# A change to a kernel

A Trainium2 kernel in raw Bass. Each change is traced through the code before it is run; then its result is given, and at the end why.

## The inputs

From the reference program:

~~~python
D_MODEL = 1024
BATCH = 1
SEQ = 512
DEPTH = 1
GRID_W = 64
CTX_LEN = 256
N_HEADS = 4
D_KEY = D_MODEL // 2
D_VAL = D_MODEL
HEAD_K = D_KEY // N_HEADS
HEAD_V = D_VAL // N_HEADS
DECAY_RANK = 16
DECAY_TAU = 16.0
CHUNK = 64
D_CONV = D_MODEL
CONV_W = 3
D_FF = ((-(-8 * D_MODEL // 3)) + 255) // 256 * 256
EPS = 1e-6
IN_SPLITS = (D_KEY, D_KEY, D_VAL, D_VAL, 2 * DECAY_RANK, D_CONV, D_CONV, D_CONV, D_MODEL, D_MODEL)
N_IN = sum(IN_SPLITS)
DEPTH_2 = 2
D_CONV_2 = D_MODEL // 2
N_CONV_GROUPS = 4
CONV_WIDTH = 31
D_POOL = D_MODEL // 2
POOL_WINDOWS = (2, 4, 8, 16)
N_POOL_GROUPS = len(POOL_WINDOWS)
POOL_GROUP = D_POOL // N_POOL_GROUPS
HG_HEADS = 8
HG_DK = D_MODEL // HG_HEADS
HG_DV = HG_DK
D_HG = HG_HEADS * HG_DK
D_FF_2 = -(-8 * D_MODEL // (3 * 256)) * 256
N_EVEN = (DEPTH_2 + 1) // 2
N_ODD = DEPTH_2 // 2
_drawn_inputs = setup_inputs
def setup_inputs(seed=0):
    out = dict(first_inputs(seed))
    for name, value in second_inputs(seed + 1).items():
        if name != "x":
            out[name + "_2"] = value
    return out
def setup_inputs(seed=0):
    import zlib
    import numpy as np
    out = dict(_drawn_inputs(seed))
    spreads = {}
    factors = {'ctx': 2.906,
     'c_ctx': 4.319,
     'b_ada': 3.015,
     'g_mix': 4.414,
     'b_dec': 7.336,
     'g_head': 36.529,
     'g_ffn': 20.154,
     'cp_dw_b_2': 5.142,
     'cp_ln_b_2': 8.0,
     'hg_gn_g_2': 2.696}
    for name, (base, spread) in spreads.items():
        noise = np.random.default_rng([zlib.crc32(name.encode()), seed]).standard_normal(out[name].shape)
        drawn = base * np.exp(spread * noise) if base else spread * noise
        out[name] = __import__('jax').numpy.asarray(drawn.astype(out[name].dtype))
    for name, factor in factors.items():
        out[name] = (out[name] * factor).astype(out[name].dtype)
    return out
~~~

## The kernel

This version passes the check below. Parts that the changes do not touch are left out, as marked.

~~~python
from contextlib import ExitStack
import numpy as np
import concourse.bass as bass
import concourse.mybir as mybir
from concourse.alu_op_type import AluOpType as ALU
ACT = mybir.ActivationFunctionType
F32 = mybir.dt.float32
F32R = mybir.dt.float32r
U32 = mybir.dt.uint32
I32 = mybir.dt.int32
P = 128
D = 1024
KC = D // P
T = 512
CTX = 256
TC = T + CTX
TT, TTC = T // P, TC // P
CH = 64
NCH, NCHC = T // CH, TC // CH
# ... lines 20 to 22 left out
HG = 8
# ... lines 24 to 30 left out
LEVELS = [32, 16, 8, 4, 2, 1]
# ... lines 32 to 45 left out
Q_CPI, Q_CPO, Q_HG, Q_HGO = 41, 44, 65, 73
Q_END = 94
KB = 1024
SBUF_AT = 16512
def at_index(t, i):
    if isinstance(i, int):
        return t[:, i]
    return t[:, bass.ds(i, 1)].squeeze(1)
# ... lines 54 to 58 left out
def build(nc, dram):
    ctx = ExitStack()
    with ctx:
# ... lines 62 to 67 left out
        ident = at("ident", [P, P], F32, 49.5)
# ... lines 69 to 72 left out
        level_mask = at("level_mask", [P, len(LEVELS), P], F32, 55872 / KB)
# ... lines 74 to 84 left out
        lb = at("lb", [P, HG], F32, 60576 / KB)
        om_lb = at("om_lb", [P, HG], F32, 60608 / KB)
# ... lines 87 to 89 left out
        o_ss = at("o_ss", [P, TT], F32, 61024 / KB)
        o_rstd = at("o_rstd", [P, TT], F32, 61088 / KB)
# ... lines 92 to 154 left out
        r_hi, r_lo = at("r_hi", [P, KC, T], F32R, 108), at("r_lo", [P, KC, T], F32R, 124)
        hq, hk, hb, hg, hv = ([at(f"{n}{i}", [P, T], F32, 140 + 10 * i + 2 * m) for i in range(2)]
                              for m, n in enumerate(("hq", "hk", "hb", "hg", "hv")))
        hv_tok, hkd_tok = at("hv_tok", [P, TT, P], F32, 160), at("hkd_tok", [P, TT, P], F32, 162)
        hx = [at(f"hx{i}", [P, T], F32, 164 + 2 * i) for i in range(6)]
        hqb, hkd = at("hqb", [P, T], F32, 176), at("hkd", [P, T], F32, 178)
        hd = [at(f"hd{i}", [P, T], F32, 180 + 2 * i) for i in range(2)]
        he = [at(f"he{i}", [P, T], F32, 184 + 2 * i) for i in range(2)]
        hs = at("hs", [P, TT, P], F32, 188)
        hst = at("hst", [P, NCH, P], F32, 190)
        ho_tok = at("ho_tok", [P, TT, P], F32, 194)
        hsf = at("hsf", [P, T], F32, 196)
        hval = at("hval", [P, T], F32, 198)
        hlf = at("hlf", [P, T], F32, 200)
        hdec = at("hdec", [P, NCH], F32, 206)
        hsquares = at("hsquares", [P, T], F32, 202)
        ps = ctx.enter_context(nc.psum_tensor("ps", [P, 8, 512], F32))
# ... lines 172 to 178 left out
        S = Semaphores()
        raw_full, hi_done, lo_done, unit_done = ([S[f"{n}{s}"] for s in range(4)]
# ... lines 181 to 187 left out
        def wait_former(eng, sem, count):
            if not (isinstance(count, int) and count == 0):
                eng.wait_ge(sem, count)
# ... lines 191 to 388 left out
        def pe_unit(pe, bank, s, q, hi, lo, ready=None):
# ... lines 390 to 427 left out
        def pe_qkv(pe):
            def unit(u):
                s, q, bank = u % 4, u // 4, u % 2
# ... lines 431 to 453 left out
        def pe_gla(pe):
            pe.wait_ge(S["v_read"], 8)
            def turn_back(h, tok):
                pe.wait_ge(S["o_tok_ready"], 2 * h + 2)
                if tok is o_tok:
                    pe.wait_ge(S["z_log"], 6 * h + 7)
                    pe.wait_ge(S["decay_sum"], 10 * h + 11)
                for c in range(TT):
                    for half in range(2):
                        mm = pe.transpose(ps[:, 6 + half, c * P:(c + 1) * P],
                                          tok[c // 2][:, c % 2, half * P:(half + 1) * P], ident[:, :])
                mm.then_inc(S["oT_mm"], 1)
# ... lines 466 to 548 left out
        def pe_merge(pe):
            def merge(r, order=None):
                units = ((og_hi, og_lo, "og_lo"), (h1_hi, h1_lo, None), (y_hi, y_lo, "y_lo"), (h1_hi, h1_lo, None))
# ... lines 552 to 564 left out
        def pe_mix(pe):
            def output(s, k):
                return products(pe, ps[:, s, :], s, k, mg_hi[:, k, :], mg_lo[:, k, :], k == 0, k == KC - 1)
            for s in (0, 1):
                pe.wait_ge(lo_done[s], Q_MIX + 1)
# ... lines 570 to 574 left out
            for s in (0, 1):
                output(s, KC - 1).then_inc(unit_done[s], 1)
# ... lines 577 to 585 left out
        def pe_ffn(pe, e, h_base, resid_base, n_acc=None):
# ... lines 587 to 603 left out
            with pe.Fori(0, KC // 2) as m:
                for p in range(2):
# ... lines 606 to 609 left out
                    for s in range(4):
                        pe.wait_ge(lo_done[s], q + 1)
# ... lines 612 to 617 left out
        def pe_cp(pe):
# ... lines 619 to 644 left out
            def output(s, k):
                return products(pe, ps[:, s, :], s, k, cat_hi[:, k, :], cat_lo[:, k, :], k == CPC, k == CPC - 1)
            def pooled(s):
                pe.wait_ge(lo_done[s], Q_CPO + 1)
                pe.wait_ge(S["cat_lo_p"], CPC)
                for k in range(CPC, KC):
                    output(s, k)
# ... lines 652 to 656 left out
            for s in range(1, 4):
                pooled(s)
            for k in range(CPC):
                pe.wait_ge(S["cat_lo_a"], k + 1)
                for s in range(4):
                    mm = output(s, k)
                    if k == CPC - 1:
# ... lines 664 to 685 stand in the diff
                pe.wait_ge(S["hg_i_read"], g + 1)
                wait_former(pe, S["ho_tok_ready"], g)
                for c in range(TT):
# ... lines 689 to 704 stand in the diff
                wait_former(pe, S["hg_state"], 7 * g)
                for n in range(7):
# ... lines 707 to 719 stand in the diff
                mm.then_inc(S["ho_mm"], 1)
            pe_pair(pe, Q_HG, h_hi, h_lo, h_ready(pe, 32))
# ... lines 722 to 754 stand in the diff
        @block.tensor
        def _(pe):
            pe_start(pe)
            pe_qkv(pe)
            pe_gla(pe)
            pe_merge(pe)
            pe_mix(pe)
# ... lines 762 to 769 left out
        def act_hi(act, s, q, n=D):
            act.wait_ge(raw_full[s], 16 * (q + 1))
            wait_former(act, unit_done[s], q)
            act.activation(w_hi[s][:, 0:n], raw[s][:, 0:n], ACT.Copy).then_inc(hi_done[s], 1)
        def act_power(act, out, mean, sem, done, eps=eps, between=None):
            act.activation(out, mean, ACT.Ln, bias=eps[:, :]).then_inc(sem, 1)
            if between:
                between()
            act.wait_ge(sem, done + 1)
            act.activation(out, out, ACT.Exp, scale=-0.5).then_inc(sem, 1)
        def act_rstd(act, i, out, mean):
            act_power(act, out, mean, S["norm_rstd"], 2 * i)
        def act_start(act):
            act.wait_ge(S["dve_step"], 3)
            act.activation(lb_t[:, :], lb_t[:, :], ACT.Exp).then_inc(S["cond_ready"], 1)
            act.wait_ge(S["small_in"], 16)
            act.activation(cond[:, :, :], cond[:, :, :], ACT.Silu).then_inc(S["cond_ready"], 1)
            for i, (loaded, squared, cols) in enumerate((("x_in", "norm_sq", slice(0, T)), ("ctx_in", "ctx_sq", slice(T, TC)))):
                act.wait_ge(S[loaded], 16)
                for k in range(KC):
                    if k >= 2:
                        act.wait_ge(S["sq0_mm"], KC * i + k - 1)
                    act.activation(sq0[k % 2][:, cols], x_all[:, k, cols], ACT.Square, scale=ROOT).then_inc(S[squared], 1)
            act.wait_ge(S["dd_in"], 48)
            act.activation(dd_hi[:, :], dd_raw[:, :], ACT.Copy).then_inc(S["dd_hi"], 1)
# ... lines 795 to 802 left out
            for k in range(KC):
                act.wait_ge(S["x_normed"], k + 1)
                act.wait_ge(S["mod1_ready"], 2 * k + 2)
                for v, (cols, _) in enumerate(sides):
                    ins = act.activation(x_all[:, k, cols], x_all[:, k, cols], ACT.Identity, bias=mod1[:, k, v:v + 1],
# ... lines 808 to 810 left out
                for cols, hi in sides:
                    ins = act.activation(hi[:, k, :], x_all[:, k, cols], ACT.Copy)
                ins.then_inc(S["h_hi"], 1)
        def act_qkv(act):
            act.wait_ge(S["dd_mm"], 1)
            act.activation(dd_sb[:, 0:T], ps[0:32, 6, :], ACT.Copy).then_inc(S["qkv_lat_read"], 1)
            for u in range(16):
# ... lines 818 to 822 left out
                elif u < 8:
                    act.activation(k_sb[:, s, 0:T], ps[:, u % 2, :], ACT.Copy).then_inc(S["qkv_lat_read"], 1)
                else:
                    if u >= 10:
                        act.wait_ge(S["v_turned"], u - 9)
                    act.activation(vT[u % 2][:, 0:T], ps[:, u % 2, :], ACT.Copy).then_inc(S["qkv_lat_read"], 1)
                act_hi(act, s, q + 1)
        def act_gla(act):
            act.wait_ge(S["v_read"], 8)
            def decay_weights(h, d):
# ... lines 833 to 835 left out
                act.activation(b_dec_h[:, :], v_dyn("b_dec", h + 4 * d), ACT.Copy).then_inc(S["b_dec_copied"], 1)
                act.activation(w_up_h[:, :], at_index(w_up[:, d, :, :], h), ACT.Copy).then_inc(S["w_up_copied"], 1)
            def turned_back(h):
                act.wait_ge(S["oT_mm"], h + 1)
                act.activation(spare[:, 8:9], ones[:, 0:1], ACT.Copy)
                act.activation(at_index(v_sb, h)[:, 0:T], ps[:, 6, :], ACT.Copy).then_inc(S["oT_read_a"], 1)
            def head(h):
                for d in range(2):
# ... lines 844 to 852 left out
                    act.activation(t0[:, :], t0[:, :], ACT.Exp, scale=-1.0).then_inc(S["z_log"], 1)
# ... lines 854 to 858 left out
                    act.activation(k_dec[:, :], t1[:, :], ACT.Exp, scale=inv).then_inc(S["decay_exp"], 1)
                    act.wait_ge(S["decay_sum"], 5 * w + 5)
                    wait_former(act, S["kd_scores_mm"], 3 * w)
                    act.activation(q_mid[:, :], t0[:, 0:T], ACT.Exp, scale=inv).then_inc(S["decay_exp"], 1)
                    act.activation(k_mid[:, :], t0[:, 0:T], ACT.Exp, scale=-inv).then_inc(S["decay_exp"], 1)
                    wait_former(act, S["inter_mm"], 8 * w)
                    act.activation(q_dec[:, :], t2[:, 0:T], ACT.Exp, scale=inv).then_inc(S["decay_exp"], 1)
                    wait_former(act, S["state_step"], 11 * w)
                    act.activation(dec[:, :], t2[:, W_LAST[d]:TC:CH], ACT.Exp, scale=inv).then_inc(S["decay_exp"], 1)
# ... lines 868 to 870 left out
                    act.activation(cc_sb[:, :], ps[:, 0, :], ACT.Copy).then_inc(S["cc_read"], 1)
# ... lines 872 to 876 left out
                    act.activation(at_index(g_sb, w), ps[:, 3, :], ACT.Copy).then_inc(S["g_read"], 1)
# ... lines 878 to 890 left out
                for c in range(TT):
                    squares = t1[:, T:TC] if c == 3 else t2[:, c * HEAD_V:(c + 1) * HEAD_V]
                    act.activation(squares, ps[:, 4 + c // 2, (c % 2) * HEAD_V:(c % 2 + 1) * HEAD_V], ACT.Square,
                                   scale=1.0 / HEAD_V ** 0.5, accum_out=o_ss[:, c:c + 1]).then_inc(S["o_ss"], 1)
                act.wait_ge(S["o_ss"], 4 * h + 4)
# ... lines 896 to 902 left out
        def act_gated(act):
            for j in range(KC + 1):
# ... lines 905 to 908 left out
                if j >= 1:
                    act.wait_ge(S["og_val"], j)
                    act.activation(og_hi[:, j - 1, :], og_val[(j - 1) % 2][:, :], ACT.Copy).then_inc(S["og_hi"], 1)
            act.wait_ge(unit_done[1], Q_MERGE + 1)
            act.activation(sig_a[:, :], ps[:, 1, :], ACT.Sigmoid).then_inc(S["sig_a"], 1)
            for k in range(KC):
                if k == 4:
                    act_hi(act, 0, Q_MERGE + 1)
                act.activation(y_hi[:, k, :], y_sb[:, k, :], ACT.Copy).then_inc(S["y_hi"], 1)
        def act_merge(act):
            act.wait_ge(S["y_lo"], KC)
            def merge(r):
                q = r + Q_MERGE
                if not isinstance(r, int):
                    wait_former(act, S["merge_a"], r)
                    act.wait_ge(unit_done[1], q + 1)
                    act.activation(sig_a[:, :], ps[:, 1, :], ACT.Sigmoid).then_inc(S["sig_a"], 1)
# ... lines 926 to 929 left out
                act.activation(sig_b[:, :], ps[:, 3, :], ACT.Sigmoid).then_inc(S["sig_b"], 1)
# ... lines 931 to 936 left out
                act.activation(at_index(mg_hi, r), mrg_v[:, :], ACT.Copy).then_inc(S["mg_hi"], 1)
# ... lines 938 to 943 left out
        def act_high(act, n, gain):
            act.activation(h_hi[:, n, :], x[:, n, :], ACT.Copy, scale=gain).then_inc(S["h_hi"], 1)
        def act_resid(act, i, q0, resid_base, per_round, sizes, last=False, gain=None, twice=False):
# ... lines 947 to 964 left out
        def act_split(act, val_base, shift=None):
            for k in range(KC):
                act.wait_ge(S["h_val"], val_base + k + 1)
                if shift is None:
                    act.activation(h_hi[:, k, :], nv[k % 2][:, :], ACT.Copy).then_inc(S["h_hi"], 1)
# ... lines 970 to 973 left out
        def act_ffn(act, e, i, resid_base, last=False, gain=None, twice=False):
            def hidden(r):
                q = r + Q_FFI[e]
                for p in range(2):
# ... lines 978 to 987 left out
                    act.activation(at_index(gu_hi, 2 * r + p), fval[p][:, :], ACT.Copy).then_inc(S[f"ffn_hi{p}"], 1)
# ... lines 989 to 991 left out
            act_resid(act, i, Q_FFO[e], resid_base, 1, FFO_N, last, gain, twice)
        def act_cp(act):
            for r in range(2):
                q = r + Q_CPI
                for p in range(2):
                    act.wait_ge(S["cp_scaled"], 4 * r + 2 * p + 1)
                    act.activation(csg[p][:, :], csg[p][:, :], ACT.Sigmoid).then_inc(S[f"conv_sg{p}"], 1)
                    act_hi(act, 2 * p, q + 1)
                    act_hi(act, 2 * p + 1, q + 1)
            for s in range(4):
                act.wait_ge(unit_done[s], Q_CPI + 3)
                act.activation(u_sb[:, s, UPAD:], ps[:, s, :], ACT.Copy).then_inc(S["cp_u"], 1)
                act_hi(act, s, Q_CPO)
            for i in range(CONVW):
                if i >= 4:
                    act.wait_ge(S["tap_mm"], i - 3)
                act.activation(tap[i % 4][:, :], ident[:, :], ACT.Copy, scale=v_at("dw_w", 3 * CONVW + i))\
# ... lines 1009 to 1011 left out
            for g in range(CPC):
                act.wait_ge(S["pool_mm"], g + 1)
                act.activation(cat_hi[:, CPC + g, :], ps[:, g, :], ACT.Copy, scale=v_at("pool_scale", g))\
# ... lines 1015 to 1020 left out
            for g in range(CPC):
                act.wait_ge(S["ln_val"], g + 1)
                if g >= 2:
                    act.wait_ge(S["cat_lo_a"], g - 1)
                act.activation(lns[g % 2][:, :], lnv[g % 2][:, :], ACT.Silu, bias=v_at("ln_b", g)).then_inc(S["ln_silu"], 1)
                act.wait_ge(S["ln_silu"], g + 1)
                act.activation(cat_hi[:, g, :], lns[g % 2][:, :], ACT.Copy).then_inc(S["cat_hi_a"], 1)
        def act_hg(act):
# ... lines 1029 to 1043 stand in the diff
                        def part(t):
# ... lines 1045 to 1095 stand in the diff
            full = [D] * 4
            act_start(act)
            act_qkv(act)
            act_gla(act)
            act_gated(act)
            act_merge(act)
            act_resid(act, 1, Q_MIX, 0, 4, full)
# ... lines 1103 to 1106 left out
            act_power(act, rstd_xg[:, :], ps[:, 7, :], S["norm_rstd"], 4, eps_xg)
# ... lines 1108 to 1115 left out
            act_resid(act, 6, Q_HGO, 32, 4, full, gain=lambda k: v_at("norm_ffn", 8 + k))
            act_rms(act, 7)
            act_ffn(act, 2, 7, 40, last=True)
            act_rms(act, 8)
        def dve_start(dve):
            dve.wait_ge(S["vec_in"], 16)
            dve.tensor_tensor(lb[:, :], v_at("lb_logits", 0, HG), v_at("lb_logits", HG, HG), ALU.max).then_inc(S["dve_step"], 1)
            dve.wait_ge(S["dve_step"], 1)
            for i in range(2):
                dve.tensor_tensor(lb_t[:, i * HG:(i + 1) * HG], v_at("lb_logits", i * HG, HG), lb[:, :], ALU.subtract)\
# ... lines 1126 to 1129 left out
            dve.tensor_tensor(om_lb[:, :], lb_t[:, 0:HG], lb_t[:, HG:2 * HG], ALU.add).then_inc(S["dve_step"], 1)
            dve.wait_ge(S["dve_step"], 4)
            dve.reciprocal(om_lb[:, :], om_lb[:, :]).then_inc(S["dve_step"], 1)
            dve.wait_ge(S["dve_step"], 5)
            dve.tensor_tensor(lb[:, :], lb_t[:, HG:2 * HG], om_lb[:, :], ALU.mult).then_inc(S["dve_step"], 1)
            dve.wait_ge(S["dve_step"], 6)
            dve.tensor_scalar(om_lb[:, :], lb[:, :], -1.0, 1.0, ALU.mult, ALU.add).then_inc(S["dve_step"], 1)
# ... lines 1137 to 1140 left out
            def modulation(k):
                for i, n in enumerate((k, KC + k)):
# ... lines 1143 to 1146 left out
                    for v in range(2):
                        ins = dve.tensor_tensor_reduce(ada1_out[v][:, :], ada1_w[a % 4][:, :], cond[:, v, :], 1.0, 0.0,
                                                       ALU.mult, ALU.add, accum_out=mod1[:, n, v:v + 1])
# ... lines 1150 to 1152 left out
                dve.tensor_tensor(mod1[:, both, :], mod1[:, both, :], wide(vec[:, VEC["b_ada"]:VEC["b_ada"] + 16][:, both], 2),
                                  ALU.add).then_inc(S["mod1_ready"], 1)
# ... lines 1155 to 1186 left out
        def dve_gla(dve):
# ... lines 1188 to 1193 left out
            def turned_back(h):
                dve.wait_ge(S["oT_mm"], h + 1)
                dve.tensor_scalar(at_index(v_sb, h)[:, T:2 * T], ps[:, 7, :], 1.0, None, ALU.mult).then_inc(S["oT_read_d"], 1)
            def head(h):
                for d in range(2):
# ... lines 1199 to 1204 left out
                    dve.tensor_scalar(t1[:, :], z_ps[:, 0:TC], b_dec_h[:, :], 0.0, ALU.add, ALU.min).then_inc(S["decay_sum"], 1)
                    dve.wait_ge(S["decay_sum"], 5 * w + 1)
                    dve.wait_ge(S["z_log"], 3 * w + 3)
                    dve.tensor_tensor(t1[:, :], t1[:, :], t0[:, :], ALU.subtract).then_inc(S["decay_sum"], 1)
                    dve.wait_ge(S["decay_sum"], 5 * w + 2)
                    wait_former(dve, S["decay_exp"], 5 * w)
                    wait_former(dve, S["o_ss"], 4 * h)
# ... lines 1212 to 1223 left out
                    for i, (t, n, src) in enumerate(((k_dec, TC, k_sb), (q_mid, T, q_sb), (k_mid, T, k_sb),
                                                     (q_dec, T, q_sb))):
                        dve.wait_ge(S["decay_exp"], 5 * w + i + 1)
                        dve.tensor_tensor(t[:, :], t[:, :], at_index(src, h)[:, 0:n], ALU.mult).then_inc(S["decayed"], 1)
# ... lines 1228 to 1235 left out
                    dve.scalar_tensor_tensor(out=yr[:, :, 1:CH], in0=ur[:, :, 0:CH - 1], scalar=v_dyn("w_conv", w),
                                             in1=yr[:, :, 1:CH], op0=ALU.mult, op1=ALU.add).then_inc(S["conv3"], 1)
                    dve.wait_ge(S["conv3"], 5 * w + 3)
                    dve.scalar_tensor_tensor(out=yr[:, :, 0:CH - 1], in0=ur[:, :, 1:CH], scalar=v_dyn("w_conv", w + 16),
                                             in1=yr[:, :, 0:CH - 1], op0=ALU.mult, op1=ALU.add).then_inc(S["conv3"], 1)
# ... lines 1241 to 1246 left out
                    mask = causal[d][:, :].bitcast(U32).unsqueeze(1).broadcast_to([P, TT, P])
# ... lines 1248 to 1299 left out
        def dve_merge(dve):
            def merge(r):
# ... lines 1302 to 1312 left out
                dve.tensor_tensor(mrg_v[:, :], mrg_a[:, :], mrg_b[:, :], ALU.add).then_inc(S["merged"], 1)
# ... lines 1314 to 1329 left out
        def dve_low(dve, n, h_base, gain):
            dve.wait_ge(S["h_hi"], h_base + n + 1)
            dve.scalar_tensor_tensor(out=h_lo[:, n, :], in0=x[:, n, :], scalar=gain, in1=h_hi[:, n, :].bitcast(F32),
                                     op0=ALU.mult, op1=ALU.subtract).then_inc(S["h_lo"], 1)
        def dve_resid(dve, i, q0, resid_base, per_round, bank, gate=None, source=None, h_base=None, gain=None,
                      twice=False):
# ... lines 1336 to 1352 left out
        def dve_sums(dve, i, k):
            for j, total in enumerate((acc, acc2)):
# ... lines 1355 to 1357 left out
                dve.tensor_tensor(total[:, :], total[:, :], sq[j][:, :], ALU.add).then_inc(S["norm_acc"], 1)
# ... lines 1359 to 1383 left out
        def dve_ffn(dve, e, i, resid_base, gate=None, **norm):
            def hidden(r):
                q = r + Q_FFI[e]
                for p in range(2):
# ... lines 1388 to 1408 left out
                    dve.tensor_tensor(at_index(gu_lo, 2 * r + p), fval[p][:, :], at_index(gu_hi, 2 * r + p).bitcast(F32),
                                      ALU.subtract).then_inc(S[f"ffn_lo{p}"], 1)
# ... lines 1411 to 1414 left out
        def dve_cp(dve):
# ... lines 1416 to 1442 left out
            def convolve(first, last, *js):
                nonlocal taps
                for i in range(first, last):
                    for j in js:
                        src, w = a_sb[:, j, i:i + T], v_at("dw_w", j * CONVW + i)
                        if i == 0:
                            dve.wait_ge(S[f"conv_in{j % 2}"], j // 2 + 1)
                            ins = dve.tensor_scalar(cv[:, j, :], src, w, v_at("dw_b", j), ALU.mult, ALU.add)
                        else:
                            dve.wait_ge(S["conv_dve"], taps - len(js) + 1)
                            ins = dve.scalar_tensor_tensor(out=cv[:, j, :], in0=src, scalar=w, in1=cv[:, j, :],
                                                           op0=ALU.mult, op1=ALU.add)
# ... lines 1455 to 1469 left out
            for g in range(CPC):
                dve.wait_ge(S["cat_hi_p"], g + 1)
                dve.scalar_tensor_tensor(out=cat_lo[:, CPC + g, :], in0=ps[:, g, :], scalar=v_at("pool_scale", g),
                                         in1=cat_hi[:, CPC + g, :].bitcast(F32), op0=ALU.mult, op1=ALU.subtract)\
                   .then_inc(S["cat_lo_p"], 1)
            dve.wait_ge(S["ln_sum"], 1)
            for g in range(CPC):
                dve.scalar_tensor_tensor(out=cv[:, g, :], in0=ps[:, 5, :], scalar=-1.0 / (CPC * P), in1=cv[:, g, :],
                                         op0=ALU.mult, op1=ALU.add).then_inc(S["ln_centred"], 1)
            dve_rstd(dve, 4)
            for g in range(CPC):
                if g >= 2:
                    dve.wait_ge(S["ln_silu"], g - 1)
                dve.scalar_tensor_tensor(out=lnv[g % 2][:, :], in0=cv[:, g, :], scalar=v_at("ln_g", g), in1=rstd[:, :],
                                         op0=ALU.mult, op1=ALU.mult).then_inc(S["ln_val"], 1)
                dve.wait_ge(S["cat_hi_a"], g + 1)
# ... lines 1486 to 1492 stand in the diff
                dve.wait_ge(S["hb_ready"], g + 1)
                def difference(n):
                    wait_former(dve, S["hd_used"], 13 * g + max(2 * n - 3, 0))
                    if n == 0:
                        bc = b[:, :].rearrange("p (n c) -> p n c", c=CH)
                        dve.tensor_tensor(hd[0][:, :].rearrange("p (n c) -> p n c", c=CH), wide(b[:, CH - 1:T:CH], CH), bc,
                                          ALU.subtract).then_inc(S["hd_ready"], 1)
                    else:
                        m = LEVELS[n - 1]
                        bc = b[:, :].rearrange("p (n c) -> p n c", c=2 * m)
                        dve.tensor_tensor(hd[n % 2][:, :].rearrange("p (n c) -> p n c", c=2 * m), bc,
                                          wide(b[:, m - 1:T:2 * m], 2 * m), ALU.subtract).then_inc(S["hd_ready"], 1)
                difference(0)
# ... lines 1506 to 1515 stand in the diff
                        def part(t):
# ... lines 1517 to 1543 stand in the diff
                for l in range(7):
# ... lines 1545 to 1553 stand in the diff
                    kv = ps[:, 6 + n % 2, (n // 2) * P:(n // 2 + 1) * P]
                    if n == 0:
                        dve.tensor_copy(hst[:, 1, :], kv).then_inc(S["hg_state"], 1)
                    else:
# ... lines 1558 to 1563 stand in the diff
                                  ALU.mult).then_inc(S["ho_tok_ready"], 1)
            def dyn(w):
                return slice(w, w + 1) if isinstance(w, int) else bass.ds(w, 1)
            def v_dyn_or(name, g):
                return v_at(name, g) if isinstance(g, int) else v_dyn(name, g)
            dve.memset(hs[:, :, :], 0.0).then_inc(S["zeros"], 1)
            dve.wait_ge(S["zeros"], 7)
            dve.wait_ge(S["level_step"], 1 + 3 * len(LEVELS))
            forget(0, 0)
            gate(0, 0)
# ... lines 1574 to 1592 stand in the diff
        def _(dve):
            dve_start(dve)
            dve_qkv(dve)
            dve_gla(dve)
            dve_gated(dve)
            dve_merge(dve)
            dve.wait_ge(S["mod2_ready"], KC)
            dve.scalar_tensor_tensor(out=amp2[:, :], in0=mod2[:, 16:24], scalar=1.0, in1=v_at("g_ffn", 0, 8),
                                     op0=ALU.add, op1=ALU.mult).then_inc(S["dve_step"], 1)
# ... lines 1602 to 1614 left out
            dve_resid(dve, 6, Q_HGO, 32, 4, lambda n: n % 4, h_base=40, gain=lambda k: v_at("norm_ffn", 8 + k))
# ... lines 1616 to 1623 left out
def units(w):
    k, n = w.shape
    return np.ascontiguousarray(w.reshape(k // P, P, n // P, P).transpose(2, 1, 0, 3)).reshape(n // P, P, k)
def tokens_last(a):
    return np.ascontiguousarray(a.T.reshape(KC, P, -1).transpose(1, 0, 2))
def layouts(v):
    cols = {"b_ada": v["b_ada"][0], "g_mix": v["g_mix"][0], "b_dec": v["b_dec"][0],
# ... lines 1631 to 1634 left out
            "lb_logits": v["hg_lb_logits_2"], "gn_g": v["hg_gn_g_2"][0]}
    out = {"vectors": np.concatenate([columns(cols[n]) for n, _ in VEC_SIZES], axis=1)}
# ... lines 1637 to 1640 left out
    out["w_decay"] = units(w_in[:, dd:dd + P])[0]
# ... lines 1642 to 1644 left out
    out["w_qkv"] = units(w_in[:, q:g]).reshape(4, 4, P, D)
    def rounds(*parts):
        return np.ascontiguousarray(np.stack([units(p) for p in parts], axis=1))
# ... lines 1648 to 1678 left out
~~~

## The check

Each version is built for the chip and then run in the instruction-level simulator with its race detector on. The run must end, and the outputs must be finite and agree with the reference within bounds. A version can fail by a data race, a semaphore race, a deadlock, NaN or inf, wrong values, a read of memory that it has not written, or a refusal by the build. The simulator fills memory that was never written with NaN and refuses most reads of bytes that still belong to an earlier tile.

## Change 1, to the kernel above

~~~diff
--- before.py
+++ after.py
@@ -664,22 +664,25 @@
                         mm.then_inc(unit_done[s], 1)
             pe_columns(pe, Q_CPO + 1, cat_hi, cat_lo, 16)
         def pe_hg(pe):
-            taken = ("hg_f_read", "hg_q_read", "hg_i_read", "hg_g_read")
-            def units(w, free, between=None):
+            taken = ("hf_ready", "hg_q_read", "hg_i_read", "hg_g_read")
+            def later(ap, l):
+                m = LEVELS[l - 1]
+                return ap.rearrange("p (b a m) -> p b a m", a=2, m=m)[:, :, 1, :]
+            def units(w, free, after={}):
                 for s in range(4):
                     free(s)
                     pe_unit(pe, s, s, w + Q_HG, h_hi, h_lo)
-                    if s == 1 and between:
-                        between()
+                    if s in after:
+                        after[s]()
             def turn_back(g):
                 pe.wait_ge(S["ho_tok_ready"], g + 1)
                 pe.wait_ge(S["hkd_tok_ready"], g + 1)
                 for c in range(TT):
                     mm = pe.transpose(ps[:, 4, c * P:(c + 1) * P], ho_tok[:, c, :], ident[:, :])
                 mm.then_inc(S["hoT_mm"], 1)
-            def mix(g, par, heads_taken, banks=4):
+            def within(g, par, heads_taken, banks):
                 pe.wait_ge(S["hkd_ready"], g + 1)
-                wait_former(pe, S["hval_ready"], g)
+                wait_former(pe, S["r_lo"], g)
                 for c in range(TT):
                     mm = pe.transpose(ps[:, 4, c * P:(c + 1) * P], hkd[:, c * P:(c + 1) * P], ident[:, :])
                 mm.then_inc(S["hkd_mm"], 1)
@@ -689,16 +692,19 @@
                     mm = pe.transpose(ps[:, 5, c * P:(c + 1) * P], hv[par][:, c * P:(c + 1) * P], ident[:, :])
                 mm.then_inc(S["hv_mm"], 1)
                 for l in range(7):
-                    if l < banks:
+                    if heads_taken is not None and l < 4:
                         pe.wait_ge(S[taken[l]], heads_taken)
-                    else:
-                        pe.wait_ge(S["hg_scores_read"], 7 * g + l - (banks - 1))
+                    if l >= len(banks):
+                        pe.wait_ge(S["hg_scores_read"], 7 * g + l - (len(banks) - 1))
                     if l:
                         pe.wait_ge(S["hx_ready"], 12 * g + 2 * l)
                     for c in range(TT):
                         cols = slice(c * P, (c + 1) * P)
-                        a, b = (hk[par], hq[par]) if l == 0 else (hx[l - 1], hx[l - 1])
-                        mm = pe.matmul(ps[:, l % banks, cols], a[:, cols], b[:, cols], start=True, stop=True)
+                        if l == 0:
+                            mm = pe.matmul(ps[:, banks[0], cols], hk[par][:, cols], hq[par][:, cols], start=True, stop=True)
+                        else:
+                            mm = pe.matmul(later(ps[:, banks[l % len(banks)], cols], l), hx[l - 1][:, cols],
+                                           later(hx[l - 1][:, cols], l), start=True, stop=True)
                     mm.then_inc(S["hg_scores_mm"], 1)
                 pe.wait_ge(S["hkd_tok_ready"], g + 1)
                 pe.wait_ge(S["hv_tok_ready"], g + 1)
@@ -707,13 +713,14 @@
                     rows = slice(n % 2 * CH, n % 2 * CH + CH)
                     pe.matmul(ps[:, 6 + n % 2, (n // 2) * P:(n // 2 + 1) * P], hkd_tok[rows, n // 2, :],
                               hv_tok[rows, n // 2, :], start=True, stop=True).then_inc(S["hkv_mm"], 1)
+            def across(g):
                 pe.wait_ge(S["hg_scores_read"], 7 * g + 7)
                 for c in range(TT):
                     pe.matmul(ps[:, 5, c * P:(c + 1) * P], hs[:, c, :], hv_tok[:, c, :], start=(c == 0), stop=False,
                               skip_group_check=True)
                 pe.wait_ge(S["hqb_ready"], g + 1)
+                pe.wait_ge(S["hg_state"], 7 * g + 7)
                 for n in range(1, NCH):
-                    pe.wait_ge(S["hg_state"], 7 * g + n)
                     rows = slice(n % 2 * CH, n % 2 * CH + CH)
                     mm = pe.matmul(ps[rows, 5, (n // 2) * P:(n // 2 + 1) * P], hqb[:, n * CH:(n + 1) * CH], hst[:, n, :],
                                    start=False, stop=(n == NCH - 1), skip_group_check=True)
@@ -722,33 +729,36 @@
             for s in (2, 3):
                 pe_unit(pe, s, s, Q_HG, h_hi, h_lo)
             units(1, lambda s: pe.wait_ge(S[taken[s]], 1))
-            mix(0, 0, 2)
+            within(0, 0, 2, (0, 1, 2, 3))
             last_score = (5, 6, 7, 4)
             with pe.Fori(0, 3) as m:
                 for p in range(2):
                     units(2 * m + (2 + p), lambda s: pe.wait_ge(S["hg_scores_read"], 14 * m + (7 * p + last_score[s])),
-                          between=lambda: turn_back(2 * m + p))
-                    mix(2 * m + (1 + p), 1 - p, 2 * m + (3 + p))
+                          {0: lambda: across(2 * m + p), 2: lambda: turn_back(2 * m + p)})
+                    within(2 * m + (1 + p), 1 - p, 2 * m + (3 + p), (0, 1, 2, 3))
             def output(s, k0, k1):
                 for k in range(k0, k1):
                     pe.wait_ge(S["r_lo"], k + 1)
                     mm = products(pe, ps[:, s, :], s, k, r_hi[:, k, :], r_lo[:, k, :], k == 0, k == KC - 1)
                 return mm
-            for s in (2, 3):
+            def begin(s):
                 pe.wait_ge(lo_done[s], Q_HGO + 1)
                 pe.wait_ge(S["hg_scores_read"], 7 * (HG - 1))
-                if s == 3:
-                    turn_back(6)
-                output(s, 0, 6)
-            mix(7, 1, HG, banks=2)
-            for s in (2, 3):
+            begin(2)
+            output(2, 0, 6)
+            across(6)
+            begin(3)
+            output(3, 0, 6)
+            begin(0)
+            output(0, 0, 6)
+            turn_back(6)
+            within(7, 1, None, (6, 7, 1))
+            for s in (2, 3, 0):
                 output(s, 6, 7)
-            for s in (0, 1):
-                pe.wait_ge(lo_done[s], Q_HGO + 1)
-                pe.wait_ge(S["hg_scores_read"], 7 * HG)
-                output(s, 0, 7)
-                if s == 0:
-                    turn_back(7)
+            across(7)
+            pe.wait_ge(lo_done[1], Q_HGO + 1)
+            output(1, 0, 7)
+            turn_back(7)
             for s in range(4):
                 output(s, 7, 8).then_inc(unit_done[s], 1)
             pe_columns(pe, Q_HGO + 1, r_hi, r_lo, 32)
@@ -1029,15 +1039,13 @@
             def log(g):
                 act.wait_ge(S["hf_ready"], g + 1)
                 act.activation(hlf[:, :], hlf[:, :], ACT.Ln).then_inc(S["hlog_ready"], 1)
-            def decays(g, par):
+            def decays(g, par, between=None):
                 act.wait_ge(S["hd_ready"], 7 * g + 1)
                 wait_former(act, S["hkd_mm"], g)
                 act.activation(hkd[:, :], hd[0][:, :], ACT.Exp).then_inc(S["hd_used"], 1)
-                wait_former(act, S["ho_mm"], g)
-                act.activation(hqb[:, :], hb[par][:, :], ACT.Exp).then_inc(S["hqb_exp"], 1)
-                wait_former(act, S["hg_state"], 7 * g)
-                act.activation(hdec[:, :], hb[par][:, CH - 1:T:CH], ACT.Exp).then_inc(S["hdec_ready"], 1)
                 for i, m in enumerate(LEVELS):
+                    if i == 3 and between:
+                        between()
                     act.wait_ge(S["hd_ready"], 7 * g + i + 2)
                     wait_former(act, S["hx_ready"], 12 * g + 2 * max(i - 1, 0))
                     for half, scale in ((0, -1.0), (1, 1.0)):
@@ -1045,51 +1053,58 @@
                             return t[:, :].rearrange("p (b a m) -> p b a m", a=2, m=m)[:, :, half, :]
                         act.activation(part(he[i % 2]), part(hd[(i + 1) % 2]), ACT.Exp, scale=scale)\
                            .then_inc(S["hd_used"], 1)
+                wait_former(act, S["hg_state"], 7 * g)
+                act.activation(hdec[:, :], hb[par][:, CH - 1:T:CH], ACT.Exp).then_inc(S["hdec_ready"], 1)
+                wait_former(act, S["ho_mm"], g)
+                act.activation(hqb[:, :], hb[par][:, :], ACT.Exp).then_inc(S["hqb_exp"], 1)
             def take(w, par, between=None):
                 q = w + Q_HG
                 act.wait_ge(unit_done[0], q + 1)
-                wait_former(act, S["hf_ready"], w)
-                act.activation(hsf[:, :], ps[:, 0, :], ACT.Sigmoid).then_inc(S["hg_f_read"], 1)
+                act.activation(ps[:, 0, :], ps[:, 0, :], ACT.Sigmoid).then_inc(S["hg_f_read"], 1)
                 act_hi(act, 0, q + 1)
                 act.wait_ge(unit_done[1], q + 1)
                 act.activation(hq[par][:, :], ps[:, 1, :], ACT.Copy).then_inc(S["hg_q_read"], 1)
                 act_hi(act, 1, q + 1)
-                if between:
-                    between()
                 act.wait_ge(unit_done[2], q + 1)
                 act.activation(hv[par][:, :], ps[:, 2, :], ACT.Copy).then_inc(S["hg_i_read"], 1)
                 act_hi(act, 2, q + 1)
+                if between:
+                    between()
                 act.wait_ge(unit_done[3], q + 1)
                 act.activation(hg[par][:, :], ps[:, 3, :], ACT.Sigmoid).then_inc(S["hg_sig"], 1)
                 act_hi(act, 3, q + 1)
             def high(g):
                 wait_apart(act, S["hval_ready"], g + 1)
-                act.activation(at_index(r_hi, g), hval[:, :], ACT.Copy).then_inc(S["r_hi"], 1)
-            def mix(g, last=False):
+                act.activation(at_index(r_hi, g), ps[:, 4, :], ACT.Copy).then_inc(S["r_hi"], 1)
+            def key_rows(g):
                 act.wait_ge(S["hkd_mm"], g + 1)
                 wait_former(act, S["hkv_mm"], 7 * g)
                 act.activation(hkd_tok[:, :, :].rearrange("p c k -> p (c k)"), ps[:, 4, :], ACT.Copy)\
                    .then_inc(S["hkd_tok_ready"], 1)
+            def root(g):
                 act.wait_ge(S["ho_mm"], g + 1)
                 for c in range(TT):
                     act.activation(hsquares[:, c * P:(c + 1) * P], ps[:, 5, c * P:(c + 1) * P], ACT.Square,
                                    scale=1.0 / P ** 0.5, accum_out=o_ss[:, c:c + 1])\
                        .then_inc(S["ho_ss"], 1)
                 act.wait_ge(S["ho_ss"], 4 * g + 4)
-                act_power(act, o_rstd[:, :], o_ss[:, :], S["ho_rstd"], 2 * g, between=None if last else lambda: log(g + 1))
+                act_power(act, o_rstd[:, :], o_ss[:, :], S["ho_rstd"], 2 * g)
             take(0, 0)
             log(0)
             decays(0, 0)
             take(1, 1)
-            mix(0)
+            key_rows(0)
+            log(1)
             with act.Fori(0, 3) as m:
                 for p in range(2):
-                    decays(2 * m + (1 + p), 1 - p)
+                    decays(2 * m + (1 + p), 1 - p, between=lambda: root(2 * m + p))
                     take(2 * m + (2 + p), p, between=lambda: high(2 * m + p))
-                    mix(2 * m + (1 + p))
-            decays(7, 1)
+                    key_rows(2 * m + (1 + p))
+                    log(2 * m + (2 + p))
+            decays(7, 1, between=lambda: root(6))
             high(6)
-            mix(7, last=True)
+            key_rows(7)
+            root(7)
             high(7)
         @block.scalar
         def _(act):
@@ -1486,7 +1501,7 @@
                 dve.tensor_tensor(cat_lo[:, g, :], lns[g % 2][:, :], cat_hi[:, g, :].bitcast(F32), ALU.subtract)\
                    .then_inc(S["cat_lo_a"], 1)
         def dve_hg(dve):
-            def decays(g, par):
+            def decays(g, par, between=None):
                 k, qq, b = hk[par], hq[par], hb[par]
                 dve.wait_ge(S["hlog_ready"], g + 1)
                 dve.tensor_tensor_scan(b[:, :], keep[:, 0:T], hlf[:, :], 0.0, ALU.mult, ALU.add).then_inc(S["hb_ready"], 1)
@@ -1506,10 +1521,10 @@
                 difference(1)
                 dve.wait_ge(S["hd_used"], 13 * g + 1)
                 dve.tensor_tensor(hkd[:, :], hkd[:, :], k[:, :], ALU.mult).then_inc(S["hkd_ready"], 1)
-                dve.wait_ge(S["hqb_exp"], g + 1)
-                dve.tensor_tensor(hqb[:, :], hqb[:, :], qq[:, :], ALU.mult).then_inc(S["hqb_ready"], 1)
                 wait_former(dve, S["hg_scores_mm"], 7 * g)
                 for i, m in enumerate(LEVELS):
+                    if i == 4 and between:
+                        between()
                     if i < 5:
                         difference(i + 2)
                     for half, src in ((0, k), (1, qq)):
@@ -1517,27 +1532,28 @@
                             return t[:, :].rearrange("p (b a m) -> p b a m", a=2, m=m)[:, :, half, :]
                         dve.wait_ge(S["hd_used"], 13 * g + 2 * i + 2 + half)
                         dve.tensor_tensor(part(hx[i]), part(he[i % 2]), part(src), ALU.mult).then_inc(S["hx_ready"], 1)
+                dve.wait_ge(S["hqb_exp"], g + 1)
+                dve.tensor_tensor(hqb[:, :], hqb[:, :], qq[:, :], ALU.mult).then_inc(S["hqb_ready"], 1)
             def forget(w, par):
                 dve.wait_ge(S["hg_f_read"], w + 1)
-                dve.tensor_scalar(hlf[:, :], hsf[:, :], om_lb[:, dyn(w)], lb[:, dyn(w)], ALU.mult, ALU.add)\
+                dve.tensor_scalar(ps[:, 0, :], ps[:, 0, :], om_lb[:, dyn(w)], lb[:, dyn(w)], ALU.mult, ALU.add)\
                    .then_inc(S["hf_step"], 1)
                 dve.wait_ge(S["hf_step"], 2 * w + 1)
-                dve.tensor_scalar(hk[par][:, :], hlf[:, :], -1.0, 1.0, ALU.mult, ALU.add).then_inc(S["hf_step"], 1)
-                dve.tensor_scalar(hlf[:, :], hlf[:, :], 1e-19, None, ALU.max).then_inc(S["hf_ready"], 1)
+                dve.tensor_scalar(hk[par][:, :], ps[:, 0, :], -1.0, 1.0, ALU.mult, ALU.add).then_inc(S["hf_step"], 1)
+                dve.tensor_scalar(hlf[:, :], ps[:, 0, :], 1e-19, None, ALU.max).then_inc(S["hf_ready"], 1)
             def gate(w, par):
                 dve.wait_ge(S["hg_sig"], w + 1)
                 dve.tensor_tensor(hg[par][:, :], hg[par][:, :], ps[:, 3, :], ALU.mult).then_inc(S["hg_g_read"], 1)
             def finish(g, par):
                 dve.wait_ge(S["hoT_mm"], g + 1)
                 dve.wait_ge(S["hg_g_read"], g + 1)
-                dve.scalar_tensor_tensor(out=hval[:, :], in0=ps[:, 4, :], scalar=v_dyn_or("gn_g", g),
+                dve.scalar_tensor_tensor(out=ps[:, 4, :], in0=ps[:, 4, :], scalar=v_dyn_or("gn_g", g),
                                          in1=hg[par][:, :], op0=ALU.mult, op1=ALU.mult).then_inc(S["hval_ready"], 1)
             def low(g):
                 dve.wait_ge(S["r_hi"], g + 1)
-                dve.tensor_tensor(at_index(r_lo, g), hval[:, :], at_index(r_hi, g).bitcast(F32), ALU.subtract)\
+                dve.tensor_tensor(at_index(r_lo, g), ps[:, 4, :], at_index(r_hi, g).bitcast(F32), ALU.subtract)\
                    .then_inc(S["r_lo"], 1)
-            def mix(g, par, banks=4):
-                wait_former(dve, S["r_lo"], g)
+            def within(g, banks=(0, 1, 2, 3)):
                 dve.wait_ge(S["hv_mm"], g + 1)
                 wait_former(dve, S["ho_mm"], g)
                 dve.tensor_copy(hv_tok[:, :, :].rearrange("p c k -> p (c k)"), ps[:, 5, :]).then_inc(S["hv_tok_ready"], 1)
@@ -1545,9 +1561,16 @@
                     dve.wait_ge(S["hg_scores_mm"], 7 * g + l + 1)
                     wait_former(dve, S["hg_scores_read"], 7 * g + l)
                     dve.memset(spare[:, l:l + 1], 0.0)
-                    mask = ident[:, :] if l == 0 else level_mask[:, l - 1, :]
-                    dve.copy_predicated(hs[:, :, :], mask.bitcast(U32).unsqueeze(1).broadcast_to([P, TT, P]),
-                                        ps[:, l % banks, :].rearrange("p (c t) -> p c t", t=P)).then_inc(S["hg_scores_read"], 1)
+                    bank = ps[:, banks[l % len(banks)], :]
+                    if l == 0:
+                        dve.copy_predicated(hs[:, :, :], ident[:, :].bitcast(U32).unsqueeze(1).broadcast_to([P, TT, P]),
+                                            bank.rearrange("p (c t) -> p c t", t=P)).then_inc(S["hg_scores_read"], 1)
+                        continue
+                    m = LEVELS[l - 1]
+                    mask = level_mask[:, l - 1, :].bitcast(U32).rearrange("p (b a m) -> p b a m", a=2, m=m)[:, :, 1, :]
+                    dve.copy_predicated(hs[:, :, :].rearrange("p c (b a m) -> p c b a m", a=2, m=m)[:, :, :, 1, :],
+                                        mask.unsqueeze(1).broadcast_to([P, TT, P // (2 * m), m]),
+                                        bank.rearrange("p (c b a m) -> p c b a m", c=TT, a=2, m=m)[:, :, :, 1, :])                       .then_inc(S["hg_scores_read"], 1)
                 dve.wait_ge(S["hdec_ready"], g + 1)
                 dve.wait_ge(S["hkv_mm"], 7 * g + 7)
                 for n in range(7):
@@ -1558,6 +1581,7 @@
                         dve.wait_ge(S["hg_state"], 7 * g + n)
                         dve.scalar_tensor_tensor(out=hst[:, n + 1, :], in0=hst[:, n, :], scalar=hdec[:, n:n + 1], in1=kv,
                                                  op0=ALU.mult, op1=ALU.add).then_inc(S["hg_state"], 1)
+            def normalise(g):
                 dve.wait_ge(S["ho_rstd"], 2 * g + 2)
                 wait_former(dve, S["hoT_mm"], g)
                 dve.tensor_tensor(ho_tok[:, :, :], ps[:, 5, :].rearrange("p (c v) -> p c v", v=P), wide(o_rstd[:, :], P),
@@ -1574,19 +1598,20 @@
             decays(0, 0)
             forget(1, 1)
             gate(1, 1)
-            mix(0, 0)
+            within(0)
             with dve.Fori(0, 3) as m:
                 for p in range(2):
-                    decays(2 * m + (1 + p), 1 - p)
+                    decays(2 * m + (1 + p), 1 - p, between=lambda: normalise(2 * m + p))
+                    forget(2 * m + (2 + p), p)
                     finish(2 * m + p, p)
-                    forget(2 * m + (2 + p), p)
                     low(2 * m + p)
                     gate(2 * m + (2 + p), p)
-                    mix(2 * m + (1 + p), 1 - p)
+                    within(2 * m + (1 + p))
+            decays(7, 1, between=lambda: normalise(6))
             finish(6, 0)
-            decays(7, 1)
             low(6)
-            mix(7, 1, banks=2)
+            within(7, (6, 7, 1))
+            normalise(7)
             finish(7, 1)
             low(7)
         @block.vector
~~~

### Trace

1. Hunks in order.
 - PE `pe_hg`: `taken[0]` becomes `hf_ready`. `later` selects the query half of a level's columns. `units` takes an `after` map. `mix` is split into `within` (banks 4, 5, score banks, kv banks 6/7) and `across` (bank 5).
 - PE loop and tail: `across` and `turn_back` go between units. The tail is reordered, and head 7 scores use banks (6, 7, 1).
 - ACT: `hdec` and `hqb` move behind the levels. The sigmoid is in place in bank 0. `high` reads bank 4. `mix` becomes `key_rows` and `root`, and `log` is separate.
 - DVE: `hqb` multiply moves to the end of `decays`. `forget`, `finish` and `low` work in PSUM banks 0 and 4. `within` copies only query columns, and `normalise` is split out.

2. Bank 0 in place. ACT does `act.activation(ps[:, 0, :], ps[:, 0, :], ACT.Sigmoid)` after `unit_done[0]`. DVE waits `hg_f_read`, scales in place, waits `hf_step` 2w+1, then reads twice, the last read raising `hf_ready`. All is F32 with one PSUM input, legal per the Trainium skill's PSUM page. Could PE rewrite bank 0 early? `units(1)` waits `hf_ready` 1. In the loop with m=0, p=0, `within(1, ...)` waits `taken[0]` = `hf_ready` >= 3, which is `forget(2)`. At m=2, p=1, it waits 8, which is `forget(7)`. The read for `hk` precedes the `hf_ready` op on VectorE, a strict FIFO queue. Closed.

3. `hlf` and `hk` reuse. `forget(2)` overwrites `hlf`, last read by the scan of head 1, which DVE itself waited for with `hb_ready`. It overwrites `hk[0]`, last used by PE's level 0 for head 0. `decays(1)` waits `hg_scores_mm` 7 first. `log(2)` waits `hf_ready` 3. Closed.

4. Bank 4. In order: hkd transposes, `key_rows`, `turn_back`, `finish` in place, `high`, `low`, next hkd transposes. `turn_back(g)` waits `hkd_tok_ready` g+1. `finish` waits `hoT_mm`. `high` waits `hval_ready`. `low` waits `r_hi`. `within(g)` waits `r_lo` g. Every step of the chain is ordered.

5. Half columns. At l=1, m=32. `later(ps[:, bank, cols], 1)` is [128, 2, 32], and the moving operand has the same shape. At l=6, m=1, both are [128, 64, 1]. Stationary `hx` is full, so partitions are keys and columns are queries. DVE reads `[:, :, :, 1, :]` of [P, 4, b, 2, m], the same columns PE wrote. The mask is broadcast to [P, 4, P//(2m), m], so counts agree. Three free dims are used. Does the write leave stale score columns in `hs`? The early half is not written, and `hs` was set to 0 at the start with `dve.memset(hs[:, :, :], 0.0)`. The mask construction is left out; the level structure (keys from half 0, queries from half 1) makes its true entries lie in query columns. No fault on the printed lines.

6. `across(g)`. It reads `hs`, `hv_tok`, `hqb`, `hst`. It waits `hg_scores_read` 7g+7, `hqb_ready` g+1, `hg_state` 7g+7. The `hv_tok_ready` wait is earlier in `within`. Overwrites: DVE `within(g+1)` waits `ho_mm` g+1 before `hv_tok`, `hs` and `hst`; ACT waits the same before `hqb`. Closed.

7. Deadlock, middle trip m=1, p=0. PE issues unit s=0 of head 4 and `across(2)`, which needs only DVE's `within(2)` and the `hqb` multiply, both complete earlier in DVE order. ACT in `decays(3)` at i=3 runs `root(2)` on `ho_mm` 3. DVE at i=4 runs `normalise(2)` on `ho_rstd` 6. PE's `turn_back(2)` after s=2 has `ho_tok_ready` 3. DVE `forget(4)` needs ACT's sigmoid of bank 0, which is first in `take(4)`. `finish(2)` follows, and ACT's `high(2)` comes after unit 2, not after unit 3. No cycle appears. In the tail, `output(s, 0, 6)` needs `r_lo` 6, given by `low(5)`, and `turn_back(6)` needs `normalise(6)` inside `decays(7)`, fed by `across(6)`. It also progresses.

8. Head 7 score banks, entry. `within(7, 1, None, (6, 7, 1))` puts l=0..6 on banks 6, 7, 1, 6, 7, 1, 6. Are 6 and 7 free of head 6's kv? `across(6)` waited `hg_state` 49, so all seven kv reads are done. Bank 1 was last read as a score of head 6, and `begin` waits `hg_scores_read` 49. With `len(banks)` = 3, l=3 waits 49+1, l=4 waits 51, l=5 waits 52, l=6 waits 49+4 = 53. Reuse among the scores is safe.

9. Head 7 score banks, exit. After l=6, PE runs
 `pe.wait_ge(S["hkd_tok_ready"], g + 1)`, `pe.wait_ge(S["hv_tok_ready"], g + 1)`, `wait_former(pe, S["hg_state"], 7 * g)`,
 then `pe.matmul(ps[:, 6 + n % 2, (n // 2) * P:(n // 2 + 1) * P], ...)`.
 For g=7, n=0 this writes bank 6, columns 0 to 127. Bank 6 still holds l=6's scores. Is DVE's read of them finished? The strongest score wait before it is `hg_scores_read` 53, meaning reads l=0..3 only. The l=6 read needs count 56, and l=4 in bank 7 needs 54.

10. Could another wait cover it indirectly? `hv_tok_ready` 8 is raised at the top of DVE's `within(7)`, before any score read. `hkd_tok_ready` 8 is raised by `key_rows(7)`, which waits `hkd_mm` 8 and `hkv_mm` 49 and follows `high(6)` on `hval_ready` 7; that comes from `finish(6)`, before `within(7)`. `hg_state` 49 belongs to head 6. The wait `hg_scores_read` 7g+7 stands only in `across(7)`, after the kv matmuls. In the former `mix` head 7's scores were in banks 0 and 1, so kv in 6 and 7 met nothing; the same holds for heads 0 to 6 now, on banks 0 to 3.

11. Consequence. DVE reads bank 6 for l=6 only after `hg_scores_mm` 56, which is the matmul directly ahead of kv n=0 on PE. PE therefore writes bank 6 while, or before, DVE reads columns 0 to 127 of it. The kv n=1 write to bank 7 similarly is unordered with the l=4 read. The Trainium skill's PSUM page says a TensorE write with a VectorE read in one bank and quadrant collides and is not arbitrated by the chip; semaphores must guard the bank.

12. Remaining tail. `output(1, 0, 7)` follows `across(7)`, which waits 56, so bank 1 is free. Banks 2, 3 and 0 are held by the output sums, and head 7 no longer uses them. `turn_back(7)` waits `ho_tok_ready` 8. Nothing more is found.

13. Weighing. The in-place PSUM chains, the half-column copies and the new ordering close. The missing order between head 7's kv matmuls in banks 6 and 7 and DVE's last score reads there exists on every schedule; overwritten scores would also spoil values, but the race is met first. The forecast is a data race in PSUM.

Verdict before the run: it fails with a data race (chance of passing: 4 in 100).

### Result

The version failed with a data race.

~~~text
PsumBankConflict: PSUM bank conflict (core 0): DVE READ(ps) and the earlier PE WRITE(ps) both use PSUM bank 7, partitions 0-31, and nothing orders them: the earlier instruction is PE instruction #7786 and engine DVE is only synchronized with PE instructions through #7776.
Prior Instruction I-5918 :  PE Matmult out=[dt.float32@ps_set+3584:[[4096, 128], [1, 128]]] in=[dt.float32@hv_tok_202_set+32768:[[512, 64], [1, 128]], dt.float32@hkd_tok_203_set+32768:[[512, 64], [1, 128]]] start_tensor_calc=True stop_tensor_calc=True tile_size=(64, 128) tile_position=(64, 0)  update:S[hkv_mm]++1
Current Instruction I-10832 : DVE CopyPredicated out=[dt.float32@hs_216_set+4:[[512, 128], [8, 64], [1, 4]]] in=[dt.uint32@level_mask_68_set+388:[[768, 128], [0, 4], [8, 16], [1, 4]], dt.float32@ps_set+3588:[[4096, 128], [8, 64], [1, 4]]]  update:S[hg_scores_read]++1
~~~

## Trying a fix

Steps 9 to 11 found this. PE #7786 is the kv matmul n=1 of head 7, at `ps` 3584, bank 7 column 0; I-10832 reads the l=4 scores there. A wait for `hg_scores_read` 56 must precede kv n=0, which also covers l=6 in bank 6.

~~~diff
--- before.py
+++ after.py
@@ -709,4 +709,6 @@
                 pe.wait_ge(S["hkd_tok_ready"], g + 1)
                 pe.wait_ge(S["hv_tok_ready"], g + 1)
+                if 6 in banks:
+                    pe.wait_ge(S["hg_scores_read"], 7 * g + 7)
                 wait_former(pe, S["hg_state"], 7 * g)
                 for n in range(7):
~~~

Count 56 follows all seven score reads of head 7, so both kv banks are free. DVE makes those reads before it waits for `hkv_mm`, hence no cycle. Heads 0 to 6 keep their code, since their score banks lack 6. The remaining risk is a later fault in `across(7)`, the last output sums or the values, which the stop hid; the semaphore chains there close on the printed lines. Chance of passing: 90 in 100.

The patched version passed the check.

The run confirms that the wait closes the race and that the rest of the change passes with it; the patched version was not run on a chip. The patch cures the fault. For n=1 alone 54 would do, but n=0 ahead of it on PE needs 56. It gives up the overlap of head 7's kv matmuls with DVE's last score reads.

## Why change 1 failed

The deciding rule is on the Trainium skill's PSUM page: a TensorE write and a VectorE read in one bank and quadrant need a semaphore between them. That page says colliding reads return wrong data, so a chip is exposed too; the kv matmuls can also overwrite scores that are not yet read. Before the change head 7's scores lay in banks 0 and 1, away from kv, so the rotating wait needed to guard only score against score. Not run on a chip.

The trace in hindsight. The forecast was right, by the right cause. Steps 9 and 10 decided it, and both hold. Step 9 led with bank 6 and l=6; the message names the bank 7 pair that step 11 also gave. The bank 6 pair is equally unordered in the code, but was not reported. Step 5 leaned on the left-out mask construction; the patched version, which keeps the half-column copies, settles that doubt for the simulator, as it does the in-place PSUM chains and the reordered tail.

To carry over. When score tiles are moved into PSUM banks that a later matmul group writes, check that the last score read of each bank is ordered before the group's first write to that bank, in the quadrants that both touch. A rotating wait of l - (len(banks) - 1) leaves the final tiles' reads unwaited.
